# Fixed SBUF start alignment for the split float32r matmul operands

A Trainium2 kernel in Tile, reviewed for correctness before it was run.

## The reference

~~~python
import jax, jax.numpy as jnp
from jax import lax
import numpy as np
D_MODEL = 1024
BATCH = 1
SEQ = 512
DEPTH = 2
N_CONV_LAYERS = DEPTH // 2
N_ATTN_LAYERS = DEPTH - N_CONV_LAYERS
CONV_WIDTH = 3
HEAD_DIM = 64
N_HEADS = D_MODEL // HEAD_DIM
BRANCHES = ((128, 1), (512, 4), (2048, 16))
N_BRANCHES = len(BRANCHES)
Q_WIDTH = N_BRANCHES * N_HEADS * HEAD_DIM
D_FF = -(-8 * D_MODEL // (3 * 256)) * 256
ROPE_THETA = 10000.0
RMS_EPS = 1e-6
NEG_INF = -1e30
kernel_name = "yoco_shortconv_dilated_attention_trunk"
def rms_norm(x, g):
    xf = x.astype(jnp.float32)
    y = xf * lax.rsqrt(jnp.mean(xf * xf, axis=-1, keepdims=True) + RMS_EPS)
    return (y * g.astype(jnp.float32)).astype(x.dtype)
def rope(t, positions):
    half = HEAD_DIM // 2
    inv_freq = ROPE_THETA ** (-jnp.arange(half, dtype=jnp.float32) / half)
    ang = positions.astype(jnp.float32)[..., None] * inv_freq
    cos = jnp.cos(ang)[:, :, None, :]
    sin = jnp.sin(ang)[:, :, None, :]
    t1 = t[..., :half].astype(jnp.float32)
    t2 = t[..., half:].astype(jnp.float32)
    out = jnp.concatenate([t1 * cos - t2 * sin, t2 * cos + t1 * sin], axis=-1)
    return out.astype(t.dtype)
def short_conv_mixer(x, w_in, conv_w, w_out):
    b_gate, c_gate, h = jnp.split(x @ w_in, 3, axis=-1)
    u = c_gate * h
    rhs = conv_w[:, None, :].astype(u.dtype)
    conv = lax.conv_general_dilated(
        u, rhs, window_strides=(1,), padding=[(CONV_WIDTH - 1, 0)],
        dimension_numbers=("NWC", "WIO", "NWC"), feature_group_count=u.shape[-1])
    return (b_gate * conv) @ w_out
def swiglu(x, w_gate_up, w_down):
    g, u = jnp.split(x @ w_gate_up, 2, axis=-1)
    return (jax.nn.silu(g) * u) @ w_down
def dilated_branch(q, k, v, window, dilation):
    band = window // dilation
    B, S, H, Dh = q.shape
    chunk = dilation * band
    Sp = -(-S // chunk) * chunk
    nb = Sp // chunk
    pad = ((0, 0), (0, Sp - S), (0, 0), (0, 0))
    def to_blocks(t):
        t = jnp.pad(t, pad).reshape(B, nb, band, dilation, H, Dh)
        return t.transpose(0, 3, 4, 1, 2, 5)
    def with_prev(t):
        prev = jnp.pad(t, ((0, 0), (0, 0), (0, 0), (1, 0), (0, 0), (0, 0)))[:, :, :, :-1]
        return jnp.concatenate([prev, t], axis=4)
    qb = to_blocks(q * (HEAD_DIM ** -0.5))
    kk = with_prev(to_blocks(k))
    vv = with_prev(to_blocks(v))
    s = jnp.einsum("brhnqd,brhnkd->brhnqk", qb, kk).astype(jnp.float32)
    qi = jnp.arange(band)[:, None]
    kj = jnp.arange(2 * band)[None, :]
    dist = qi + band - kj
    in_band = (dist >= 0) & (dist <= band)
    has_prev = (kj >= band)[None] | (jnp.arange(nb)[:, None, None] > 0)
    mask = in_band[None] & has_prev
    s = jnp.where(mask, s, NEG_INF)
    m = jnp.max(s, axis=-1)
    p = jnp.exp(s - m[..., None])
    l = jnp.sum(p, axis=-1)
    o = jnp.einsum("brhnqk,brhnkd->brhnqd", p, vv.astype(jnp.float32)) / l[..., None]
    lse = m + jnp.log(l)
    o = o.transpose(0, 3, 4, 1, 2, 5).reshape(B, Sp, H, Dh)[:, :S]
    lse = lse.transpose(0, 3, 4, 1, 2).reshape(B, Sp, H)[:, :S]
    return o, lse
def dilated_attention_mixer(x, positions, k_sh, v_sh, w_q, w_o):
    B, S, _ = x.shape
    q = (x @ w_q).reshape(B, S, N_BRANCHES * N_HEADS, HEAD_DIM)
    q = rope(q, positions).reshape(B, S, N_BRANCHES, N_HEADS, HEAD_DIM)
    outs, lses = [], []
    for g, (window, dilation) in enumerate(BRANCHES):
        o, lse = dilated_branch(q[:, :, g], k_sh[:, :, g], v_sh[:, :, g], window, dilation)
        outs.append(o)
        lses.append(lse)
    wts = jax.nn.softmax(jnp.stack(lses, axis=0), axis=0)
    o = jnp.einsum("gbsh,gbshd->bshd", wts, jnp.stack(outs, axis=0))
    return o.astype(x.dtype).reshape(B, S, N_HEADS * HEAD_DIM) @ w_o
def shared_kv(h, positions, kv_norm, w_kv):
    B, S, _ = h.shape
    kv = (rms_norm(h, kv_norm) @ w_kv).reshape(B, S, 2, N_BRANCHES * N_HEADS, HEAD_DIM)
    k = rope(kv[:, :, 0], positions).reshape(B, S, N_BRANCHES, N_HEADS, HEAD_DIM)
    v = kv[:, :, 1].reshape(B, S, N_BRANCHES, N_HEADS, HEAD_DIM)
    return k, v
def setup_inputs(seed: int = 0) -> dict:
    key = jax.random.key(seed)
    ks = jax.random.split(key, 20)
    f32 = jnp.float32
    def w(k, shape, fan_in):
        return jax.random.normal(k, shape, f32) * (fan_in ** -0.5)
    def gain(k, shape):
        return 1.0 + 0.05 * jax.random.normal(k, shape, f32)
    x = jax.random.normal(ks[0], (BATCH, SEQ, D_MODEL), f32)
    offset = jax.random.randint(ks[1], (BATCH, 1), 0, 4096, dtype=jnp.int32)
    positions = offset + jnp.arange(SEQ, dtype=jnp.int32)[None, :]
    nA, nB = N_CONV_LAYERS, N_ATTN_LAYERS
    return {
        "x": x,
        "positions": positions,
        "mix_norm_pre": gain(ks[2], (DEPTH, D_MODEL)),
        "mix_norm_post": gain(ks[3], (DEPTH, D_MODEL)),
        "ffn_norm_pre": gain(ks[4], (DEPTH, D_MODEL)),
        "ffn_norm_post": gain(ks[5], (DEPTH, D_MODEL)),
        "ffn_w_gate_up": w(ks[6], (DEPTH, D_MODEL, 2 * D_FF), D_MODEL),
        "ffn_w_down": w(ks[7], (DEPTH, D_FF, D_MODEL), D_FF),
        "conv_w_in": w(ks[8], (nA, D_MODEL, 3 * D_MODEL), D_MODEL),
        "conv_w": w(ks[9], (nA, CONV_WIDTH, D_MODEL), CONV_WIDTH),
        "conv_w_out": w(ks[10], (nA, D_MODEL, D_MODEL), D_MODEL),
        "kv_norm": gain(ks[11], (D_MODEL,)),
        "w_kv": w(ks[12], (D_MODEL, 2 * Q_WIDTH), D_MODEL),
        "w_q": w(ks[13], (nB, D_MODEL, Q_WIDTH), D_MODEL),
        "w_o": w(ks[14], (nB, N_HEADS * HEAD_DIM, D_MODEL), N_HEADS * HEAD_DIM),
    }
def reference(x, positions, mix_norm_pre, mix_norm_post, ffn_norm_pre, ffn_norm_post,
              ffn_w_gate_up, ffn_w_down, conv_w_in, conv_w, conv_w_out,
              kv_norm, w_kv, w_q, w_o):
    h = x
    for layer in range(DEPTH):
        if layer == N_CONV_LAYERS:
            k_sh, v_sh = shared_kv(h, positions, kv_norm, w_kv)
        hn = rms_norm(h, mix_norm_pre[layer])
        if layer < N_CONV_LAYERS:
            y = short_conv_mixer(hn, conv_w_in[layer], conv_w[layer], conv_w_out[layer])
        else:
            j = layer - N_CONV_LAYERS
            y = dilated_attention_mixer(hn, positions, k_sh, v_sh, w_q[j], w_o[j])
        h = h + rms_norm(y, mix_norm_post[layer])
        f = swiglu(rms_norm(h, ffn_norm_pre[layer]), ffn_w_gate_up[layer], ffn_w_down[layer])
        h = h + rms_norm(f, ffn_norm_post[layer])
    return h
_drawn_inputs = setup_inputs
def setup_inputs(seed=0):
    import zlib
    import numpy as np
    out = dict(_drawn_inputs(seed))
    spreads = {}
    factors = {}
    for name, (base, spread) in spreads.items():
        noise = np.random.default_rng([zlib.crc32(name.encode()), seed]).standard_normal(out[name].shape)
        drawn = base * np.exp(spread * noise) if base else spread * noise
        out[name] = __import__('jax').numpy.asarray(drawn.astype(out[name].dtype))
    for name, factor in factors.items():
        out[name] = (out[name] * factor).astype(out[name].dtype)
    return out
~~~

## The kernel before

This version passed the check below.

~~~python
from contextlib import ExitStack, contextmanager, nullcontext
import concourse.bass as bass
import concourse.tile as tile
from concourse import mybir
from concourse._compat import with_exitstack
F32 = mybir.dt.float32
F32R = mybir.dt.float32r
BF16 = mybir.dt.bfloat16
I32 = mybir.dt.int32
U32 = mybir.dt.uint32
AF = mybir.ActivationFunctionType
ALU = mybir.AluOpType
P = 128
T = 512
NT = T // P
D = 1024
KT = D // P
DFF = 2816
NF = DFF // P
HD = 64
NH = 16
NB = 3
QW = NB * NH * HD
NG = 4
EPS = 1e-6
MAGIC = 12582912.0
RS = (27.0 / 1024.0) ** (1.0 / 15.0)
PI_IN = 3.1415925
TWO_PI = (6.28125, 0.0019350051879882812, 3.0199159819573507e-07)
@with_exitstack
def trunk(
    ctx: ExitStack,
    tc: tile.TileContext,
    x: bass.AP,
    positions: bass.AP,
    mix_norm_pre: bass.AP,
    mix_norm_post: bass.AP,
    ffn_norm_pre: bass.AP,
    ffn_norm_post: bass.AP,
    ffn_w_gate_up: bass.AP,
    ffn_w_down: bass.AP,
    conv_w_in: bass.AP,
    conv_w: bass.AP,
    conv_w_out: bass.AP,
    kv_norm: bass.AP,
    w_kv: bass.AP,
    w_q: bass.AP,
    w_o: bass.AP,
    consts: bass.AP,
    out: bass.AP,
):
    nc = tc.nc
    PSUM = bass.MemoryType.PSUM
    keep = ctx.enter_context(tc.tile_pool(name="keep", bufs=1))
    wp = ctx.enter_context(tc.tile_pool(name="wp", bufs=2))
    dram = ctx.enter_context(tc.tile_pool(name="dram", bufs=2, space=bass.MemoryType.DRAM))
    psum = ctx.enter_context(tc.tile_pool(name="psum", bufs=4, space=PSUM))
    h = keep.tile([P, NT, D], F32, name="h")
    ident = keep.tile([P, P], F32, name="ident")
    cst = keep.tile([P, 2 + 512], F32, name="cst")
    invf, sgn = cst[:, 0:1], cst[:, 1:2]
    maskA, maskB = cst[:, 2:258], cst[:, 258:514]
    xp = [keep.tile([P, KT * T], F32R, name=n) for n in ("xh", "xl")]
    xh, xl = (t.rearrange("p (t k n) -> p t k n", t=NT, n=P) for t in xp)
    zh, zl = (t.rearrange("p (k r j) -> p k r j", k=KT, r=4) for t in xp)
    TJ = P // 4
    cos = keep.tile([P, T], F32, name="cos")
    sin = keep.tile([P, T], F32, name="sin")
    rows = keep.tile([40, P], F32, name="rows")
    cols = keep.tile([P, 40], F32, name="cols")
    taps, gq, gkv = cols[:, 0:24], cols[:, 24:32], cols[:, 32:40]
    def bank(tag, name):
        return psum.tile([P, T], F32, tag=tag, name=name)
    def split(hi, lo, src):
        return [nc.scalar.copy(hi, src).ins,
                nc.vector.tensor_tensor(lo, src, hi.bitcast(F32), ALU.subtract).ins]
    latest = []
    def load(src, a, b):
        raw = wp.tile([P, a, b], F32, tag="raw", name="raw")
        latest[:] = [nc.sync.dma_start(raw, src).ins]
        return raw
    def parts(src, gain=None, pool=wp, bufs=6):
        _, a, b = src.shape
        wh = pool.tile([P, a, b], F32R, tag="wh", name="wh", bufs=bufs)
        wl = pool.tile([P, a, b], F32R, tag="wl", name="wl", bufs=bufs)
        if gain is not None:
            for i in range(0, a, a // 2):
                ks = slice(i, i + a // 2)
                g = gain[:, ks].rearrange("p (a x) -> p a x", x=1)
                nc.vector.tensor_tensor(
                    src[:, ks], src[:, ks], g.broadcast_to([P, a // 2, b]), ALU.mult)
        split(wh, wl, src)
        return wh, wl
    def load_cols(w, c0):
        return load(w[:, c0:c0 + 256].rearrange("(k p) n -> p k n", p=P), KT, 256)
    def feature_mm(jobs, t0, t1, attn):
        outs = []
        for ps, _ in jobs:
            if attn:
                ps = ps.rearrange("p (r j) -> p r j", r=4)[:, :, t0 * TJ:t1 * TJ]
            else:
                ps = ps[:, t0 * P:t1 * P].rearrange("p (t n) -> p t n", n=P)
            outs.append(ps)
        x = [z[:, :, :, t0 * TJ:t1 * TJ] for z in (zh, zl)] if attn else [
            z[:, t0:t1].rearrange("p t k n -> p k t n") for z in (xh, xl)]
        todo = [(k, p) for k in range(KT) for p in range(3)]
        if t1 - t0 < NT:
            todo.sort(key=lambda kp: kp[1])
        for i, (k, p) in enumerate(todo):
            for ps, (_, (wh, wl)) in zip(outs, jobs):
                nc.tensor.matmul(ps, (wh, wl, wh)[p][:, k, :], x[p == 2][:, k],
                                 start=i == 0, stop=i == len(todo) - 1)
    @contextmanager
    def behind(marks):
        with ExitStack() as stack:
            for m in marks:
                stack.enter_context(tc.issue_after(m))
            yield
    def feature_mms(makers, between=None, attn=False, marks=((), ())):
        half = NT // 2
        if between is None:
            pairs = [m() for m in makers]
            for i in range(0, len(pairs), 2):
                feature_mm(pairs[i:i + 2], 0, NT, attn)
            return [ps for ps, _ in pairs]
        pairs = []
        for i in range(len(makers)):
            if i % 2 == 0:
                with behind(marks[i // 2]):
                    pairs += [m() for m in makers[i:i + 2]]
            feature_mm([pairs[i]], 0, half, attn)
            for f in between[i]:
                f()
        for i in range(0, len(pairs), 2):
            feature_mm(pairs[i:i + 2], half, NT, attn)
        return [ps for ps, _ in pairs]
    def makers(tag, raw, gain=None):
        return [lambda j=j: (bank(tag, tag + "f"), parts(raw[:, :, j * P:(j + 1) * P], gain))
                for j in range(2)]
    def token_mm(outs, ah, al, wh, wl, first, last):
        for i, o in enumerate(outs):
            nc.tensor.matmul(o, ah, wh[i], start=first, stop=False)
        for i, o in enumerate(outs):
            nc.tensor.matmul(o, ah, wl[i], start=False, stop=False)
        for i, o in enumerate(outs):
            mm = nc.tensor.matmul(o, al, wh[i], start=False, stop=last)
        return mm.ins
    HALF = [slice(0, 512), slice(512, 1024)]
    def square(pool, y, ssq):
        junk = pool.tile([P, 512], BF16, tag="junk", name="junk")
        return nc.scalar.activation(
            junk, y, AF.Square, scale=1.0 / 32.0, accum_out=ssq).ins
    def rsqrt_mean(pool, ssq, tag, eng=nc.gpsimd):
        a = pool.tile([P, 1], F32, tag=tag + "a", name="a")
        eng.tensor_scalar(a, ssq[:, 0:1], EPS, ssq[:, 1:2], ALU.add, ALU.add)
        yi = pool.tile([P, 1], I32, tag=tag + "y", name="yi")
        eng.tensor_scalar(yi, a.bitcast(I32), -0.5, -553033664.0, ALU.mult, ALU.add)
        y = yi.bitcast(F32)
        t = pool.tile([P, 1], F32, tag=tag + "t", name="t")
        q = pool.tile([P, 1], F32, tag=tag + "q", name="q")
        eng.tensor_scalar(t, y, a, y, ALU.mult, ALU.mult)
        eng.tensor_scalar(q, t, -RS ** 2 * 10.0 / 3.0, t, ALU.add, ALU.mult)
        eng.tensor_scalar(y, q, RS ** 4 * 5.0, y, ALU.add, ALU.mult)
        eng.tensor_scalar(t, y, a, y, ALU.mult, ALU.mult)
        eng.tensor_scalar(y, t, -RS ** 10 * 64.0 / 3.0, y, ALU.add, ALU.mult)
        return y
    def row_gain(pool, g):
        t = pool.tile([P, D], F32, tag="grow", name="grow")
        with tc.issue_after(latest[0]):
            nc.sync.dma_start(t, g.partition_broadcast(P))
        return t
    def norm_x(pool, tt, gain, eng=nc.gpsimd):
        ssq = pool.tile([P, 2], F32, tag="ssx", name="ssx")
        for i, c in enumerate(HALF):
            square(pool, h[:, tt, c], ssq[:, i:i + 1])
        hn = pool.tile([P, D], F32, tag="hg", name="hn", bufs=3)
        r = rsqrt_mean(pool, ssq, "x", eng)
        for i, c in enumerate(HALF):
            if gain is None:
                nc.vector.tensor_scalar(hn[:, c], h[:, tt, c], r, None, ALU.mult)
            else:
                g = gain[i] if isinstance(gain, list) else gain[:, c]
                nc.vector.scalar_tensor_tensor(hn[:, c], h[:, tt, c], r, g, ALU.mult, ALU.mult)
        return hn
    def to_x(tt, hn, attn=False):
        for i, c in enumerate(HALF):
            ps = bank(("mm", "at")[i], "tr").rearrange("p (k t) -> p k t", t=P)
            for k in range(4):
                nc.tensor.transpose(ps[:, k, :], hn[:, c][:, k * P:(k + 1) * P], ident)
            ks = slice(4 * i, 4 * i + 4)
            if attn:
                js = slice(tt * TJ, tt * TJ + TJ)
                ps = ps.rearrange("p k (j r) -> p k r j", r=4)
                split(zh[:, ks, :, js], zl[:, ks, :, js], ps)
            else:
                marks = split(xh[:, tt, ks, :], xl[:, tt, ks, :], ps)
        return None if attn else marks
    class Next:
        def __init__(self, pool, ys, gpost, gpre, n=0):
            self.pool, self.ys, self.n = pool, ys, n
            self.gpost, self.gpre = (g if g is None else row_gain(pool, g) for g in (gpost, gpre))
            self.hn, self.ssq, self.yg, self.marks = {}, {}, {}, {}
        def add(self, tt, n, eng=nc.gpsimd):
            y, c = self.ys[tt][n], HALF[n]
            if n == 0:
                self.ssq[tt] = self.pool.tile([P, 2], F32, tag="ssn", name="ssn")
                self.yg[tt] = self.pool.tile([P, D], F32, tag="hg", name="yg", bufs=3)
            yg = self.yg[tt]
            marks = [square(self.pool, y, self.ssq[tt][:, n:n + 1]),
                     nc.vector.tensor_tensor(yg[:, c], y, self.gpost[:, c], ALU.mult).ins]
            if n == 1:
                self.marks[tt] = marks
                r = rsqrt_mean(self.pool, self.ssq[tt], "n", eng)
                for c in HALF:
                    nc.vector.scalar_tensor_tensor(
                        h[:, tt, c], yg[:, c], r, h[:, tt, c], ALU.mult, ALU.add)
        def norm(self, tt):
            self.hn[tt] = norm_x(self.pool, tt, self.gpre)
        def x(self, tt):
            to_x(tt, self.hn.pop(tt), self.gpre is None)
        def after_half(self, tt, n):
            self.add(tt, n)
            if n == 1:
                self.norm(tt)
            if tt >= 2 and n == self.n:
                self.x(tt - 2)
        def rest(self):
            return {"between": [[], [lambda: self.x(2)], [], [lambda: self.x(3)]],
                    "marks": [self.marks[0], ()]}
    ahead = []
    def in_turn():
        return tc.issue_after(ahead[0]) if ahead else nullcontext()
    def down(apool, act, w, held_pool, after):
        nk = len(act)
        ys = [[bank("mm", f"y{tt}a"), bank("at", f"y{tt}b")] for tt in range(NT)]
        tail = 6
        held = []
        after = after(ys)
        def step(k, tt, a, w, ns=(0, 1)):
            ts = slice(tt * P, (tt + 1) * P)
            wh, wl = w
            return token_mm(
                [ys[tt][n] for n in ns], a[0][:, ts], a[1][:, ts],
                [wh[:, 0, HALF[n]] for n in ns], [wl[:, 0, HALF[n]] for n in ns],
                k == 0, k == nk - 1)
        for k in range(nk):
            if k % 2 == 0:
                raw = load(w[k * P:(k + 2) * P, :].rearrange("(j p) n -> p j n", p=P), 2, D)
            if k == nk - tail:
                hp = held_pool()
            if nk - tail <= k < nk - 4:
                pool, wk = hp, parts(raw[:, k % 2:k % 2 + 1, :], None, hp, tail - 4)
            else:
                pool, wk = apool, parts(raw[:, k % 2:k % 2 + 1, :])
            bufs = tail - 4 if pool is not apool else 4
            ah = pool.tile([P, T], F32R, tag="ah", name="ah", bufs=bufs)
            al = pool.tile([P, T], F32R, tag="al", name="al", bufs=bufs)
            split(ah, al, act[k])
            if k < nk - tail:
                for tt in range(NT):
                    step(k, tt, (ah, al), wk)
            else:
                held.append((k, (ah, al), wk))
        for tt in range(NT):
            for n in range(2):
                with in_turn():
                    for k, a, wk in held:
                        mark = step(k, tt, a, wk, (n,))
                    ahead[:] = [mark]
                with in_turn():
                    after.after_half(tt, n)
        return after
    def ffn(layer, pending, after):
        w = ffn_w_gate_up[layer]
        with ExitStack() as phase:
            apool = phase.enter_context(tc.tile_pool(name=f"a{layer}", bufs=4))
            act = []
            for n, bufs in ((1, NF - 12), (0, 12)):
                actp = tc.tile_pool(name=f"act{layer}{n}", bufs=1)
                stack = phase.enter_context(ExitStack())
                pool = stack.enter_context(actp)
                act = [pool.tile([P, T], F32, tag=f"act{k}", name="act")
                       for k in range(bufs)] + act
            for c in range(NF // 2):
                rg = load_cols(w, c * 256)
                ru = load_cols(w, DFF + c * 256)
                mg, mu = makers("mm", rg), makers("at", ru)
                ps = feature_mms(
                    [mg[0], mu[0], mg[1], mu[1]], **(pending.rest() if c == 0 else {}))
                for j in range(2):
                    s = apool.tile([P, T], F32, tag="silu", name="s", bufs=2)
                    nc.scalar.activation(s, ps[2 * j], AF.Silu)
                    nc.vector.tensor_tensor(act[2 * c + j], ps[2 * j + 1], s, ALU.mult)
            def held_pool():
                stack.close()
                return stack.enter_context(tc.tile_pool(name=f"held{layer}", bufs=2))
            return down(apool, act, ffn_w_down[layer], held_pool, after)
    def norm_pool(stack, n):
        return stack.enter_context(tc.tile_pool(name=f"norm{n}", bufs=2, side="right"))
    norm0 = ctx.enter_context(ExitStack())
    with ExitStack() as phase:
        npool = norm_pool(norm0, 0)
        apool = phase.enter_context(tc.tile_pool(name="ac", bufs=4))
        cp = phase.enter_context(tc.tile_pool(name="conv", bufs=1))
        act = [cp.tile([P, T], F32, name=f"conv{k}") for k in range(KT)]
        stack = phase.enter_context(ExitStack())
        up = stack.enter_context(tc.tile_pool(name="u", bufs=1))
        us = [up.tile([P, T + 2], F32, name=f"u{k}") for k in range(4)]
        angles = [up.tile([P, T], F32, name=f"angle{k}") for k in range(4)]
        w = conv_w_in[0]
        first = []
        g0 = npool.tile([1, D], F32, tag="grow", name="g0")
        ones = keep.tile([1, P], F32, name="ones")
        nc.vector.memset(ones, 1.0)
        for tt in range(NT):
            nc.sync.dma_start(h[:, tt, :], x[0, tt * P:(tt + 1) * P, :])
            if tt == 0:
                nc.sync.dma_start(g0, mix_norm_pre[0:1, :])
                nc.sync.dma_start(ident, consts[:, 0:P])
            if tt == 1:
                first.append(load_cols(w, D))
        nc.sync.dma_start(rows[0:24, :], conv_w[0].rearrange("j (c p) -> (j c) p", p=P))
        nc.sync.dma_start(rows[24:32, :], mix_norm_pre[1].rearrange("(c p) -> c p", p=P))
        nc.sync.dma_start(rows[32:40, :], kv_norm.rearrange("(c p) -> c p", p=P))
        zeros = npool.tile([P, T], BF16, tag="zeros", name="zeros", bufs=1)
        nc.vector.memset(zeros, 0.0)
        idle = bank("at", "idle")
        def warm(n):
            for _ in range(n):
                mark = nc.tensor.matmul(idle, zeros[:, 0:P], zeros, start=True, stop=True).ins
            return mark
        with tc.issue_after(warm(8)):
            gain0 = [bank("mm", "g0a"), bank("at", "g0b")]
            for g, c in zip(gain0, HALF):
                mark = nc.tensor.matmul(g, ones, g0[:, c], start=True, stop=True).ins
        with tc.issue_after(mark):
            mark = warm(1)
        hn0 = [norm_x(npool, tt, gain0, nc.vector) for tt in range(2)]
        with tc.issue_after(mark):
            for tt in range(2):
                marks0 = to_x(tt, hn0[tt])
        def x0(tt):
            with behind(marks0):
                hn = norm_x(npool, tt, gain0)
            to_x(tt, hn)
        for c in range(KT // 2):
            rc = first.pop() if first else load_cols(w, D + c * 256)
            rv = load_cols(w, 2 * D + c * 256)
            *pc, pv0, pv1 = feature_mms(
                makers("mm", rc) + makers("at", rv),
                [[], [lambda: x0(2)], [lambda: x0(3)], []] if c == 0 else None,
                marks=[(), marks0])
            pv = pv0, pv1
            if c == 0:
                ps = bank("mm", "colps")
                nc.tensor.transpose(ps[:, 0:40], rows, ident[0:40, 0:40])
                nc.vector.tensor_copy(cols, ps[:, 0:40])
                for u in us:
                    nc.vector.memset(u[:, 0:2], 0.0)
            rb = load_cols(w, c * 256)
            pb = feature_mms(makers("at", rb))
            for j in range(2):
                k = 2 * c + j
                u = us[k % 4]
                cs = apool.tile([P, T], F32, tag="silu", name="cs", bufs=2)
                nc.scalar.copy(cs, pc[j])
                nc.vector.tensor_tensor(u[:, 2:T + 2], pv[j], cs, ALU.mult)
                acc = act[k]
                nc.vector.tensor_scalar(acc, u[:, 0:T], taps[:, k:k + 1], None, ALU.mult)
                for s in (1, 2):
                    nc.vector.scalar_tensor_tensor(
                        acc, u[:, s:s + T], taps[:, 8 * s + k:8 * s + k + 1], acc,
                        ALU.mult, ALU.add)
                mark = nc.vector.tensor_tensor(acc, pb[j], acc, ALU.mult)
            if c == 0:
                posi = angles[0].bitcast(I32)
                with tc.issue_after(latest[0]):
                    nc.sync.dma_start(cst, consts[:, P:])
                    nc.sync.dma_start(posi, positions[0].partition_broadcast(P))
                ang, n, r = angles[1:4]
                with tc.issue_after(mark.ins):
                    nc.vector.tensor_copy(
                        n.rearrange("p (r j) -> p r j", r=4),
                        posi.rearrange("p (j r) -> p r j", r=4))
                    nc.vector.tensor_scalar(ang, n, invf, None, ALU.mult)
                    for dst, turn in ((sin, 0.0), (cos, 0.25)):
                        nc.vector.tensor_scalar(
                            n, ang, 0.15915494309189535, turn, ALU.mult, ALU.add)
                        nc.vector.tensor_scalar(n, n, MAGIC, -MAGIC, ALU.add, ALU.add)
                        nc.vector.scalar_tensor_tensor(r, n, -TWO_PI[0], ang, ALU.mult, ALU.add)
                        nc.vector.scalar_tensor_tensor(r, n, -TWO_PI[1], r, ALU.mult, ALU.add)
                        nc.vector.scalar_tensor_tensor(r, n, -TWO_PI[2], r, ALU.mult, ALU.add)
                        if turn:
                            nc.vector.tensor_scalar(r, r, 1.5707963267948966, None, ALU.add)
                        nc.vector.tensor_scalar(r, r, -PI_IN, PI_IN, ALU.max, ALU.min)
                        nc.scalar.activation(dst, r, AF.Sin)
                    nc.vector.tensor_scalar(sin, sin, sgn, None, ALU.mult)
        stack.close()
        pending = down(
            apool, act, conv_w_out[0],
            lambda: phase.enter_context(tc.tile_pool(name="heldc", bufs=2)),
            lambda ys: Next(npool, ys, mix_norm_post[0], ffn_norm_pre[0]))
    pending = ffn(0, pending, lambda ys: Next(npool, ys, ffn_norm_post[0], None))
    ys = [[None, None] for _ in range(NT)]
    ws = []
    def load_wo(n, *where):
        for c in range(2):
            raw = load(w_o[0][c * 512:(c + 1) * 512, HALF[n]].rearrange(
                "(j p) n -> p j n", p=P), 4, 512)
            for j in range(2):
                ws.append(parts(raw[:, 2 * j:2 * j + 2, :], None, *where))
    def wo_step(k, tt, n):
        wh, wl = ws[4 * n + k // 2]
        return token_mm([ys[tt][n]], xh[:, tt, k, :], xl[:, tt, k, :],
                        [wh[:, k % 2, :]], [wl[:, k % 2, :]], k == 0, k == KT - 1)
    with ExitStack() as inner:
        qkp = inner.enter_context(tc.tile_pool(name="qk", bufs=12))
        tp = inner.enter_context(tc.tile_pool(name="t", bufs=4))
        sp = inner.enter_context(tc.tile_pool(name="s", bufs=1))
        op = inner.enter_context(tc.tile_pool(name="o", bufs=1))
        vp = inner.enter_context(tc.tile_pool(name="v", bufs=1))
        pp = None
        O = op.tile([P, 6, T], F32, name="O")
        def rope(ps, name, g):
            dst = qkp.tile([P, T], F32, tag="qk", name=name)
            sw = tp.tile([P, T], F32, tag="t", name="sw")
            to = "p (b r j) -> p r b j" if g == 0 else "p (r b j) -> p r b j"
            d, w = (z.rearrange(to, r=4, b=NT) for z in (dst, sw))
            y, co, si = (z.rearrange("p (r b j) -> p r b j", r=4, b=NT) for z in (ps, cos, sin))
            for s in range(0, P, 64):
                nc.scalar.copy(w[s:s + 32], y[s + 32:s + 64])
                nc.scalar.copy(w[s + 32:s + 64], y[s:s + 32])
            nc.vector.tensor_tensor(d, y, co, ALU.mult)
            nc.vector.tensor_tensor(w, w, si, ALU.mult)
            nc.vector.tensor_tensor(dst, dst, sw, ALU.add)
            return dst
        def rope_mms(g, i, rest, fill):
            c0 = g * NH * HD + i * 256
            d = []
            ms = []
            for src, gain in ((w_q[0], gq), (w_kv, gkv)):
                tag = "at" if ms and rest else "mm"
                ms += makers(tag, load_cols(src, c0), gain)
                if not rest:
                    d += [rope(ps, f"qk{g}", g) for ps in feature_mms(ms[-2:], None, True)]
                    fill()
            if rest:
                d = [rope(ps, f"qk{g}", g) for ps in feature_mms(ms, attn=True, **rest)]
            return d[0:2], d[2:4]
        def cols0(b):
            return (0, 128) if b == 0 else (256 * b - 128, 256)
        class Heads:
            def __init__(self, i, qk):
                self.i, self.qk = i, qk
                self.pt = [pp.tile([P, 4, (896, 1024)[part]], F32, tag=f"p{part}", name=f"p{part}")
                           for part in range(2)]
                self.st = [sp.tile([P, NT, 4, 2], F32, tag=f"st{part}", name=f"st{part}")
                           for part in range(2)]
                self.vs, self.fs, self.flight, self.o = [], [], [], {}
            def p(self, part, hh, b):
                lo, n = cols0(b) if part == 0 else (256 * b, 256)
                return self.pt[part][:, hh, lo:lo + n]
            def scores(self, part, pr, b2):
                st = self.st[part]
                ps = [bank("at", "s").rearrange("p (b k) -> p b k", b=2) for _ in range(2)]
                for b in (b2, b2 + 1):
                    for e in range(2):
                        if part == 0 and b + e == 0:
                            continue
                        q, k = self.qk[e + 1 if part else 0]
                        kb = b if part else b - 1 + e
                        for h2 in range(2):
                            rw = slice(64 * h2, 64 * h2 + 64)
                            nc.tensor.matmul(
                                ps[h2][:, b - b2, e * P:(e + 1) * P],
                                q[pr][rw, b * P:(b + 1) * P], k[pr][rw, kb * P:(kb + 1) * P],
                                start=True, stop=True)
                    lo = 128 if part == 0 and b == 0 else 0
                    mask = (maskA, maskB)[part]
                    for h2 in range(2):
                        hh = 2 * pr + h2
                        nc.vector.tensor_tensor_reduce(
                            self.p(part, hh, b), ps[h2][:, b - b2, lo:], mask[:, lo:],
                            1.0, -3.0e38, ALU.add, ALU.max, st[:, b, hh, 0:1])
                if b2 == 0:
                    return
                for hh in (2 * pr, 2 * pr + 1):
                    nm = sp.tile([P, NT], F32, tag="nm", name="nm", bufs=4)
                    nc.vector.tensor_scalar(nm, st[:, :, hh, 0], -0.125, None, ALU.mult)
                    for b in range(NT):
                        p = self.p(part, hh, b)
                        nc.scalar.activation(p, p, AF.Exp, bias=nm[:, b:b + 1], scale=0.125,
                                             accum_out=st[:, b, hh, 1:2])
            def factors(self):
                other = []
                flat = [st.rearrange("p b h x -> p b (h x)") for st in self.st]
                ots = [sp.tile([P, NT, 4, 2], F32, tag=f"ot{n}", name=f"ot{n}") for n in range(2)]
                oflat = [o.rearrange("p b h x -> p b (h x)") for o in ots]
                bounce = [dram.tile([T, 8], F32, tag=f"d{n}", name=f"d{n}") for n in range(2)]
                tiles = [d.rearrange("(r b j) x -> r j b x", r=4, b=NT) for d in bounce]
                rows = [d.rearrange("(r p) x -> p r x", p=P) for d in bounce]
                for r in range(4):
                    nc.gpsimd.dma_start(tiles[0][r], flat[0][r * TJ:(r + 1) * TJ])
                nc.gpsimd.dma_start(rows[1], flat[1])
                for r in range(4):
                    nc.gpsimd.dma_start(oflat[0][r * TJ:(r + 1) * TJ], tiles[1][r])
                nc.gpsimd.dma_start(oflat[1], rows[0])
                for part in range(2):
                    a, b = self.st[part], ots[part]
                    ma, la, mb, lb = a[:, :, :, 0], a[:, :, :, 1], b[:, :, :, 0], b[:, :, :, 1]
                    mx = sp.tile([P, NT, 4], F32, tag="mx", name="mx", bufs=2)
                    ea = sp.tile([P, NT, 4], F32, tag="ea", name="ea", bufs=2)
                    eb = sp.tile([P, NT, 4], F32, tag="eb", name="eb", bufs=2)
                    f = sp.tile([P, NT, 4], F32, tag=f"f{part}", name=f"f{part}", bufs=2)
                    nc.vector.tensor_tensor(mx, ma, mb, ALU.max)
                    nc.vector.tensor_tensor(ea, ma, mx, ALU.subtract)
                    nc.vector.tensor_tensor(eb, mb, mx, ALU.subtract)
                    nc.scalar.activation(ea, ea, AF.Exp, scale=0.125)
                    nc.scalar.activation(eb, eb, AF.Exp, scale=0.125)
                    nc.vector.tensor_tensor(f, ea, la, ALU.mult)
                    nc.vector.tensor_tensor(eb, eb, lb, ALU.mult)
                    nc.vector.tensor_tensor(f, f, eb, ALU.add)
                    nc.vector.reciprocal(f, f)
                    nc.vector.tensor_tensor(f, f, ea, ALU.mult)
                    self.fs.append(f)
            def values(self, g):
                raw = load_cols(w_kv, QW + g * NH * HD + self.i * 256)
                w = [parts(raw[:, 4 * j:4 * j + 4, :], gkv[:, 4 * j:4 * j + 4]) for j in range(2)]
                v = vp.tile([P, NT, 256], F32, tag=f"v{g}", name=f"v{g}")
                self.vs.append(v)
                ps = [bank("mm", "vps").rearrange("p (b k) -> p b k", b=2) for _ in range(2)]
                def piece(n):
                    for k in range(KT):
                        wh, wl = (x[:, k % 4, :] for x in w[k // 4])
                        for p in range(3):
                            for m in range(2):
                                nc.tensor.matmul(
                                    ps[m][:, n, :], (zh, zh, zl)[p][:, k, 2 * m + n],
                                    (wh, wl, wh)[p],
                                    start=k == 0 and p == 0, stop=k == KT - 1 and p == 2)
                    if n:
                        for m in range(2):
                            rs = slice(2 * m, 2 * m + 2)
                            if g:
                                nc.scalar.copy(v[:, rs, :], ps[m])
                                continue
                            for r in (2 * m, 2 * m + 1):
                                for b in range(NT):
                                    nc.scalar.copy(
                                        v[r * TJ:(r + 1) * TJ, b, :],
                                        ps[m][b * TJ:(b + 1) * TJ, r - 2 * m, :])
                return [lambda: piece(0), lambda: piece(1)]
            def transposed(self, pr, part, hh, b2):
                trf = bank("at", "tr")
                tr = trf.rearrange("p (b k) -> p b k", b=2)
                trs = tp.tile([P, 2, 256], F32, tag="t", name="trs")
                lo0 = 128 if part == 0 and b2 == 0 else 0
                for b in (b2, b2 + 1):
                    lo = 128 if part == 0 and b == 0 else 0
                    p = self.p(part, hh, b)
                    nc.vector.tensor_scalar(
                        p, p, self.fs[part][:, b, hh:hh + 1], None, ALU.mult)
                    for e in range(lo, 256, P):
                        nc.tensor.transpose(
                            tr[:, b - b2, e:e + P], p[:, e - lo:e - lo + P], ident)
                nc.scalar.copy(trs.rearrange("p a b -> p (a b)")[:, lo0:], trf[:, lo0:])
                return trs
            def times_v(self, pr, part, b2, trs):
                new = pr not in self.o
                if new:
                    self.o[pr] = bank("at", "o")
                o = self.o[pr]
                mark = None
                for b in (b2, b2 + 1):
                    for e in range(2):
                        if part == 0 and b + e == 0:
                            continue
                        for hh in range(2):
                            orow = slice(64 * hh, 64 * hh + 64)
                            vcol = slice(128 * pr + 64 * hh, 128 * pr + 64 * hh + 64)
                            v = self.vs[1 + e][:, b, vcol] if part else self.vs[0][:, b - 1 + e, vcol]
                            out = o[orow].rearrange("p (r j) -> p r j", r=4)
                            rhs = trs[hh][:, b - b2, e * P:(e + 1) * P]
                            if part == 0:
                                out = out[:, :, b * TJ:(b + 1) * TJ]
                                rhs = rhs.rearrange("p (r j) -> p r j", r=4)
                            else:
                                out = out[:, b]
                            first = new and b == 0 and e == 0
                            with tc.issue_after(mark) if mark else nullcontext():
                                m = nc.tensor.matmul(
                                    out, v, rhs, start=first, stop=part == 0 and e == 1,
                                    skip_group_check=True).ins
                            if first:
                                mark = m
                if part == 1 or b2 == 0:
                    return
                k = 2 * self.i + pr
                if k < 6:
                    nc.scalar.copy(O[:, k, :], o)
                else:
                    heads_x(k, o)
            def units(self):
                def unit(pr, part, b2):
                    self.flight.append(((pr, part, b2), [
                        self.transposed(pr, part, hh, b2) for hh in (2 * pr, 2 * pr + 1)]))
                    if len(self.flight) > 1:
                        self.rest()
                return [lambda a=(pr, part, b2): unit(*a)
                        for pr in range(2) for part in (1, 0) for b2 in (0, 2)] + [self.rest]
            def rest(self):
                what, trs = self.flight.pop(0)
                self.times_v(*what, trs)
        def heads_x(k, o):
            split(xh[:, :, k, :].rearrange("p t (j r) -> p t j r", r=4),
                  xl[:, :, k, :].rearrange("p t (j r) -> p t j r", r=4),
                  o.rearrange("p (r t j) -> p t j r", r=4, t=NT))
        todo = []
        def fill():
            for f in todo[:2]:
                f()
            del todo[:2]
        for i in range(NG):
            qk = [rope_mms(g, i, pending.rest() if i == 0 and g == 0 else {}, fill)
                  for g in range(NB)]
            for f in todo:
                f()
            if pp is None:
                norm0.close()
                pp = inner.enter_context(tc.tile_pool(name="p", bufs=1))
            heads = Heads(i, qk)
            todo = [lambda a=(part, pr, b2): heads.scores(*a)
                    for part in range(2) for pr in range(2) for b2 in (0, 2)]
            for g in range(NB):
                for piece in heads.values(g):
                    piece()
                    fill()
            heads.factors()
            todo = heads.units()
        load_wo(0)
        for k in range(6):
            heads_x(k, O[:, k, :])
        for tt in range(NT):
            ys[tt][0] = bank("mm", f"y{tt}")
        steps = [(k, tt) for k in range(6) for tt in range(NT)]
        for n, f in enumerate(todo):
            for s in steps[3 * n:3 * n + 3]:
                wo_step(*s, 0)
            f()
    with ExitStack() as phase:
        npool = norm_pool(phase, 1)
        wo = phase.enter_context(ExitStack())
        wop = wo.enter_context(tc.tile_pool(name="wo", bufs=4))
        pending = Next(npool, ys, mix_norm_post[1], ffn_norm_pre[1], 1)
        load_wo(1, wop, 4)
        for tt in range(NT):
            ys[tt][1] = bank("at", f"y{tt}")
        tail = 7, 0
        for n in range(2):
            for k in range((6, 0)[n], tail[n]):
                for tt in range(NT):
                    wo_step(k, tt, n)
        for tt in range(NT):
            for n in range(2):
                with in_turn():
                    for k in range(tail[n], KT):
                        mark = wo_step(k, tt, n)
                    ahead[:] = [mark]
                with in_turn():
                    pending.after_half(tt, n)
        wo.close()
        class Last(Next):
            def after_half(self, tt, n):
                self.add(tt, n, nc.vector if tt == NT - 1 else nc.gpsimd)
                if n == 1:
                    for c in HALF:
                        nc.sync.dma_start(out[0, tt * P:(tt + 1) * P, c], h[:, tt, c])
        ffn(1, pending, lambda ys: Last(npool, ys, ffn_norm_post[1], None))
_INS = ["x", "positions", "mix_norm_pre", "mix_norm_post", "ffn_norm_pre", "ffn_norm_post",
        "ffn_w_gate_up", "ffn_w_down", "conv_w_in", "conv_w", "conv_w_out", "kv_norm",
        "w_kv", "w_q", "w_o"]
def _consts():
    import numpy as np
    neg = np.float32(-1e30)
    p = np.arange(P)
    c = np.zeros((P, 130 + 512), np.float32)
    c[:, 0:128] = np.eye(P, dtype=np.float32)
    half = HD // 2
    c[:, 128] = (10000.0 ** (-(np.arange(half, dtype=np.float32)) / np.float32(half))).astype(np.float32)[p % half]
    c[:, 129] = np.where(p % HD < half, -1.0, 1.0)
    q, k = p[:, None], p[None, :]
    tq, tk = (4 * (z % 32) + z // 32 for z in (q, k))
    c[:, 130:258] = np.where(tk >= tq, 0, neg)
    c[:, 258:386] = np.where(tk <= tq, 0, neg)
    c[:, 386:514] = np.where(k <= q, 0, neg)
    c[:, 514:642] = np.where((k <= q) & (k % 4 == q % 4), 0, neg)
    return c
def kernel(**inputs):
    import numpy as np
    import concourse.bacc as bacc
    from concourse.bass_utils import run_bass_kernel_spmd
    nc = bacc.Bacc("TRN2", target_bir_lowering=False, num_devices=1)
    arrays, args = {}, []
    given = {n: np.ascontiguousarray(inputs[n]) for n in _INS}
    given["consts"] = _consts()
    for name, a in given.items():
        arrays[f"in_{name}"] = a
        args.append(nc.dram_tensor(f"in_{name}", a.shape, mybir.dt.from_np(a.dtype), kind="ExternalInput").ap())
    args.append(nc.dram_tensor("out_0", (1, T, D), F32, kind="ExternalOutput").ap())
    with tile.TileContext(nc, schedule_with_timeline_sim=True) as tc:
        trunk(tc, *args)
    r = run_bass_kernel_spmd(nc, [arrays], core_ids=[0])
    return r.results[0]["out_0"]
~~~

## The change

The change makes the high and low float32r halves of every main projection operand start on a 512-byte boundary of the partition. This covers the transposed activations `xh`/`xl`, the weight parts `wh`/`wl` and the down-projection activations `ah`/`al`. A constant `LINE = 512` is passed as `align_bytes` to their `tile()` calls. Shapes, tags, buffer counts, instruction order and arithmetic are left as they were.

~~~diff
--- before.py
+++ after.py
@@ -22,8 +22,9 @@
 NB = 3
 QW = NB * NH * HD
 NG = 4
 EPS = 1e-6
+LINE = 512
 MAGIC = 12582912.0
 RS = (27.0 / 1024.0) ** (1.0 / 15.0)
 PI_IN = 3.1415925
 TWO_PI = (6.28125, 0.0019350051879882812, 3.0199159819573507e-07)
@@ -59,9 +60,9 @@
     ident = keep.tile([P, P], F32, name="ident")
     cst = keep.tile([P, 2 + 512], F32, name="cst")
     invf, sgn = cst[:, 0:1], cst[:, 1:2]
     maskA, maskB = cst[:, 2:258], cst[:, 258:514]
-    xp = [keep.tile([P, KT * T], F32R, name=n) for n in ("xh", "xl")]
+    xp = [keep.tile([P, KT * T], F32R, name=n, align_bytes=LINE) for n in ("xh", "xl")]
     xh, xl = (t.rearrange("p (t k n) -> p t k n", t=NT, n=P) for t in xp)
     zh, zl = (t.rearrange("p (k r j) -> p k r j", k=KT, r=4) for t in xp)
     TJ = P // 4
     cos = keep.tile([P, T], F32, name="cos")
@@ -80,10 +81,10 @@
         latest[:] = [nc.sync.dma_start(raw, src).ins]
         return raw
     def parts(src, gain=None, pool=wp, bufs=6):
         _, a, b = src.shape
-        wh = pool.tile([P, a, b], F32R, tag="wh", name="wh", bufs=bufs)
-        wl = pool.tile([P, a, b], F32R, tag="wl", name="wl", bufs=bufs)
+        wh = pool.tile([P, a, b], F32R, tag="wh", name="wh", bufs=bufs, align_bytes=LINE)
+        wl = pool.tile([P, a, b], F32R, tag="wl", name="wl", bufs=bufs, align_bytes=LINE)
         if gain is not None:
             for i in range(0, a, a // 2):
                 ks = slice(i, i + a // 2)
                 g = gain[:, ks].rearrange("p (a x) -> p a x", x=1)
@@ -252,10 +253,10 @@
                 pool, wk = hp, parts(raw[:, k % 2:k % 2 + 1, :], None, hp, tail - 4)
             else:
                 pool, wk = apool, parts(raw[:, k % 2:k % 2 + 1, :])
             bufs = tail - 4 if pool is not apool else 4
-            ah = pool.tile([P, T], F32R, tag="ah", name="ah", bufs=bufs)
-            al = pool.tile([P, T], F32R, tag="al", name="al", bufs=bufs)
+            ah = pool.tile([P, T], F32R, tag="ah", name="ah", bufs=bufs, align_bytes=LINE)
+            al = pool.tile([P, T], F32R, tag="al", name="al", bufs=bufs, align_bytes=LINE)
             split(ah, al, act[k])
             if k < nk - tail:
                 for tt in range(NT):
                     step(k, tt, (ah, al), wk)
~~~

## The check

The check is the build for the chip, then a run in the instruction-level simulator with its race detector on. The run must end, and the outputs must be finite and agree with the reference within bounds. The ways it can end:

A. it passes
B. a data race: two accesses to the same memory (SBUF, PSUM or DRAM) that nothing orders, a PSUM bank conflict among them
C. a semaphore race: a wait that different increments can meet, or an increment or clear that is not ordered with a wait and can change what the wait sees
D. deadlock or hang: instructions wait on each other for ever, whether the build finds the cycle, the simulator stops, or the run times out
E. NaN or inf turns up in an output or on the way
F. wrong values: finite, but they differ from the reference by more than the check allows
G. a read of memory that was never written or still holds another tile's data, or an access out of bounds
H. the build refuses the kernel: no space, an operand or instruction that the hardware rules do not allow, or a check of the builder such as low-precision accumulation
I. the chip stops the program with an error

## The review, before the run

**What moves.** Only addresses move. No instruction, access pattern, tag, `bufs` count or `issue_after` edge is edited, so the earlier version's ordering carries over.

**Ordering and slots, safe.**
- - `raw` (2), `wh`/`wl` (6 in `wp`), `ah`/`al` (4, or 2 in the held pool) and the PSUM tags `mm`/`at` (4 each, 8 banks) keep their counts. No new slot deadlock follows.
- Tile generates the waits from tile accesses and pool releases. A shifted start does not remove an edge.
- PSUM and the DRAM bounce tiles are untouched.

**Views, layout and numerics, safe.**
- The aligned tiles are 16384, 4096 or 2048 bytes per partition, all multiples of 512. Slots of one tag stay contiguous and `rearrange` views do not change.
- `xp` is still allocated whole, so `xh`/`zh` still alias as before.
- Every write still comes from `split`, so there is no unwritten read and no numeric change.

**Least trusted: SBUF space.** The Trainium skill's page "SBUF — State Buffer" gives about 208 KiB usable per partition, 212992 bytes. The count below rounds each tile to 32 bytes.

- `keep` before: `h` 16384, `ident` 512, `cst` 2056→2080, `xh`+`xl` 32768, `cos`+`sin` 4096, `rows` 512, `cols` 160, `ones` 512. Total 57024.
- `wp` before: `raw` 2×8192, `wh` and `wl` 6×4096 each. Total 65536, ending at 122560.
- After: `cst` ends at 18976, so `xh` moves to 19456, a gap of 480. `keep` ends at 57504. `raw` ends at 73888, so `wh` moves to 74240, a gap of 352. `wp` ends at 123392. The cost is 832 bytes for the whole kernel.

**Conv phase.** 123392 + `ac` 20480 + `conv` 16384 + `u` 16512 = 176768. It fits under the right-side norm pool.

**First FFN.**
- Left side: 123392 + apool 20480 (`silu` 4096, `ah`/`al` 16384) + 22 act tiles 45056 = 188928.
- `norm0` is still open on the right: `grow` 8192, `hg` 12288, `junk` 2048, `zeros` 1024, plus ten tags of small tiles × 2 × 32 = 640. Total 24192, so it starts at 188800.
- The sides overlap by 128 bytes. Before the change the left side ended at 188096, with 704 bytes free.
- The held pool (24576) exactly replaces the twelve released act tiles, so it reaches the same 188928.
- A few const bytes at the bottom of SBUF would be absorbed by the gap before `xh` and do not rescue it.

**Attention.** `qk` 24576, `t` 8192, `s` 1280, `O` 12288, `v` 12288, `p` 30720 total 89344. The end is 212736, which leaves 256 bytes. `norm0.close()` runs before `p` opens.

**Second FFN.** `norm1` has no `zeros` tile and is 23168 bytes, starting at 189824. The left end 188928 fits. The `wo` pool (32768) is closed before this phase opens its pools.

**Doubt.** The shortfall is only 128 bytes. It disappears if small tiles are packed tighter than 32 bytes per slot, if aligned tags are laid out first, or if alignment is relative to the pool base. Then the change is harmless and passes. If `tile()` does not take `align_bytes`, the build also refuses the kernel.

**Chances.** A 0.37, B 0.01, C 0.005, D 0.02, E 0.005, F 0.01, G 0.01, H 0.565, I 0.005.

Forecast: H

## The result

The version was refused by the build.

~~~text
ValueError: Not enough space for pool "heldc" with 25.875 kb per partition, max_allocated=0 in MemoryType.SB. There was 25.71875 kb per partition left
  Pool allocated at kernel.py:402
  line 712, in kernel: trunk(tc, *args)
~~~

## The repair

A later version passed the same check. Against the failing version:

~~~diff
--- before.py
+++ after.py
@@ -23,7 +23,7 @@
 QW = NB * NH * HD
 NG = 4
 EPS = 1e-6
-LINE = 512
+LINE = 256
 MAGIC = 12582912.0
 RS = (27.0 / 1024.0) ** (1.0 / 15.0)
 PI_IN = 3.1415925
@@ -56,19 +56,18 @@
     wp = ctx.enter_context(tc.tile_pool(name="wp", bufs=2))
     dram = ctx.enter_context(tc.tile_pool(name="dram", bufs=2, space=bass.MemoryType.DRAM))
     psum = ctx.enter_context(tc.tile_pool(name="psum", bufs=4, space=PSUM))
-    h = keep.tile([P, NT, D], F32, name="h")
-    ident = keep.tile([P, P], F32, name="ident")
-    cst = keep.tile([P, 2 + 512], F32, name="cst")
-    invf, sgn = cst[:, 0:1], cst[:, 1:2]
-    maskA, maskB = cst[:, 2:258], cst[:, 258:514]
     xp = [keep.tile([P, KT * T], F32R, name=n, align_bytes=LINE) for n in ("xh", "xl")]
     xh, xl = (t.rearrange("p (t k n) -> p t k n", t=NT, n=P) for t in xp)
     zh, zl = (t.rearrange("p (k r j) -> p k r j", k=KT, r=4) for t in xp)
     TJ = P // 4
+    h = keep.tile([P, NT, D], F32, name="h")
+    ident = keep.tile([P, P], F32, name="ident")
+    cst = keep.tile([P, 576], F32, name="cst")
+    invf, sgn = cst[:, 0:1], cst[:, 1:2]
+    maskA, maskB = cst[:, 2:258], cst[:, 258:514]
     cos = keep.tile([P, T], F32, name="cos")
     sin = keep.tile([P, T], F32, name="sin")
-    rows = keep.tile([40, P], F32, name="rows")
-    cols = keep.tile([P, 40], F32, name="cols")
+    cols = keep.tile([P, 64], F32, name="cols")
     taps, gq, gkv = cols[:, 0:24], cols[:, 24:32], cols[:, 32:40]
     def bank(tag, name):
         return psum.tile([P, T], F32, tag=tag, name=name)
@@ -311,7 +310,8 @@
         w = conv_w_in[0]
         first = []
         g0 = npool.tile([1, D], F32, tag="grow", name="g0")
-        ones = keep.tile([1, P], F32, name="ones")
+        ones = up.tile([1, P], F32, name="ones")
+        rows = up.tile([40, P], F32, name="rows")
         nc.vector.memset(ones, 1.0)
         for tt in range(NT):
             nc.sync.dma_start(h[:, tt, :], x[0, tt * P:(tt + 1) * P, :])
@@ -323,7 +323,7 @@
         nc.sync.dma_start(rows[0:24, :], conv_w[0].rearrange("j (c p) -> (j c) p", p=P))
         nc.sync.dma_start(rows[24:32, :], mix_norm_pre[1].rearrange("(c p) -> c p", p=P))
         nc.sync.dma_start(rows[32:40, :], kv_norm.rearrange("(c p) -> c p", p=P))
-        zeros = npool.tile([P, T], BF16, tag="zeros", name="zeros", bufs=1)
+        zeros = up.tile([P, T], BF16, name="zeros")
         nc.vector.memset(zeros, 0.0)
         idle = bank("at", "idle")
         def warm(n):
@@ -355,7 +355,7 @@
             if c == 0:
                 ps = bank("mm", "colps")
                 nc.tensor.transpose(ps[:, 0:40], rows, ident[0:40, 0:40])
-                nc.vector.tensor_copy(cols, ps[:, 0:40])
+                nc.vector.tensor_copy(cols[:, 0:40], ps[:, 0:40])
                 for u in us:
                     nc.vector.memset(u[:, 0:2], 0.0)
             rb = load_cols(w, c * 256)
@@ -376,7 +376,7 @@
             if c == 0:
                 posi = angles[0].bitcast(I32)
                 with tc.issue_after(latest[0]):
-                    nc.sync.dma_start(cst, consts[:, P:])
+                    nc.sync.dma_start(cst[:, 0:514], consts[:, P:])
                     nc.sync.dma_start(posi, positions[0].partition_broadcast(P))
                 ang, n, r = angles[1:4]
                 with tc.issue_after(mark.ins):
~~~

## Which parts matter

Each of these was run through the same check:

- the repair without its part at lines 59 to 63 (from `h = keep.tile([P, NT, D], F32, name="h")`) of the failing version: passed the check
- only the part of the repair at lines 26 to 26 (from `LINE = 512`) of the failing version: was refused by the build ("ValueError: Not enough space for pool "act00" with 24 kb per partition, max_allocated=0 in MemoryType.SB. There was 23.21875 kb per partition left /   Pool allocated at kernel.py:282 /   line 712, in kernel: trunk(tc, *args)")
- only the part of the repair at lines 314 to 314 (from `ones = keep.tile([1, P], F32, name="ones")`) of the failing version: was refused by the build ("ValueError: Not enough space for pool "act00" with 24 kb per partition, max_allocated=0 in MemoryType.SB. There was 22.21875 kb per partition left /   Pool allocated at kernel.py:282 /   line 713, in kernel: trunk(tc, *args)")
- only the part of the repair at lines 326 to 326 (from `zeros = npool.tile([P, T], BF16, tag="zeros", name="zeros", bufs=1)`) of the failing version: was refused by the build ("ValueError: Not enough space for pool "act00" with 24 kb per partition, max_allocated=0 in MemoryType.SB. There was 22.71875 kb per partition left /   Pool allocated at kernel.py:282 /   line 712, in kernel: trunk(tc, *args)")
- the repair without its part at lines 26 to 26 (from `LINE = 512`) of the failing version: was refused by the build ("ValueError: Not enough space for pool "act00" with 24 kb per partition, max_allocated=0 in MemoryType.SB. There was 23.40625 kb per partition left /   Pool allocated at kernel.py:281 /   line 712, in kernel: trunk(tc, *args)")
- the repair without its part at lines 326 to 326 (from `zeros = npool.tile([P, T], BF16, tag="zeros", name="zeros", bufs=1)`) of the failing version: was refused by the build ("ValueError: Not enough space for pool "act00" with 24 kb per partition, max_allocated=0 in MemoryType.SB. There was 23.90625 kb per partition left /   Pool allocated at kernel.py:281 /   line 712, in kernel: trunk(tc, *args)")

## Why

The build ran out of SBUF space per partition. `align_bytes=LINE` at 512 makes the builder reserve more than the gaps that alignment opens.

**The charge.** `heldc` holds four tags, `wh`, `wl`, `ah` and `al`, with 2 buffers each. Its data is 2 × (4096 + 4096 + 2048 + 2048) = 24576 bytes, or 24 kb. The message says 25.875 kb, or 26496 bytes. The extra 1920 bytes are 4 × 480, which is 512 − 32 for each aligned tag.

**The space left.** The same charge applies to pools already open when `heldc` is requested:
- `keep`: 57024 + 2 × 480 = 57984
- `wp`: 65536 + 960 = 66496
- `ac`: 20480 + 960 = 21440
- `conv`: 16384, with no aligned tag
- `norm0` on the right: 24192

They total 186496. From 212992 that leaves 26496, and the message says 25.71875 kb, or 26336. So 160 bytes are missing from this count, and the pool is refused 160 bytes short. `u` does not count, because `stack.close()` runs before `down`.

The five refused part runs confirm the model. At `act00` it leaves 23936, 22912, 23424, 24128 and 24640 bytes, in the order listed. The tool reports 23776, 22752, 23264, 23968 and 24480, always 160 less. No run shows where those 160 bytes go.

**More than one pool was over.** By the same count less the 160 bytes, as in the figures below, the failing version has 22240 bytes for `act00`, which needs 24576, and would need 26496 for `held0` in the same place. Attention would be 992 bytes over. Any such refusal was hidden behind `heldc`; none was run for this exact version.

**What the repair does.**
- `LINE = 256` cuts the charge to 224 per tag. That saves 6 × 256 = 1536 bytes in the open pools and 1024 in each held pool. Alone it gets past `heldc` and fails at `act00`. The repair without it also fails there, 608 bytes short.
- `zeros = up.tile(...)` takes 1024 bytes out of `norm0`. Without it the repair is refused at `act00`, 96 bytes short. Alone it is not enough.
- `ones` and `rows` move from `keep` to `up`, which saves 1024. The part at line 314 alone, which by the count frees only the 512 bytes of `ones` because the `rows` line in `keep` still stands, fails at `act00`. The repair without both moves was not run. By the count it would leave `act00` 96 bytes short.

All three tiles are used only in the conv phase's opening work, up to the `c == 0` trip, before `stack.close()`. The shorter lifetime therefore removes the load from later phases. This is a cure of the space fault, not a silenced check, though the alignment kept is 256 bytes and not 512. By the count `held0` then needs 25472 bytes and has 25504, a margin of 32.

**What is not part of the cure.** The repair without its part at lines 59 to 63 passed, so deleting the old `h`, `ident` and `cst` lines before `xp` is not needed. By the diff the new lines after `xp` are another part, so that run still had them; the run with `LINE` alone, which has the old order, fits the same count. That fits a charge made per tag wherever the tile stands. The larger `cst` (576) and `cols` (64) cost 320 bytes, and the slices `cst[:, 0:514]` and `cols[:, 0:40]` only follow from them.

**Not settled.** The runs show the size of the charge. They do not show the allocator code behind it, nor whether 512-byte alignment could be kept with other savings.

## On a chip

No program is produced, so nothing reaches a chip, and only the builder objects. The limit it guards is real: the Trainium skill's page "SBUF — State Buffer" gives about 208 KiB usable per partition on trn2. The 480 bytes per tag, by contrast, are the builder's own reservation, inferred from its messages, and no chip rule shown asks for them.

## The review in hindsight

The letter was right, and so was the decisive step: summing both sides of SBUF per phase and finding the margin too thin for the padding. The pool and the size were wrong.

The review charged real address gaps, "a gap of 480" and "a gap of 352", and concluded "The cost is 832 bytes for the whole kernel." It assumed without a check that a pool's reserved size grows only by the gap at its actual start. The builder's figures show 480 bytes for each aligned tag, so 1920 in `keep` and `wp` together and 960 more in `ac`.

"The held pool (24576) exactly replaces the twelve released act tiles" fails for the same reason. The pool has four aligned tags and by the count would be reserved at 26496, as `heldc` was.

The conv line, "123392 + `ac` 20480 + `conv` 16384 + `u` 16512", stops at `u` and never counts `heldc`. `down` opens that pool after `stack.close()`, and it is the one refused. The code shows the larger pool before any run: the lambda passed to `down` opens `heldc`, larger than the `u` pool it follows. On the review's own figures it would still have fitted, ending at 184832 against 188800, so the per-tag charge together with the unexplained 160 bytes is what turns that omission into a fault. Attention, given 256 bytes of slack, would be 992 over by the per-tag charge and the unexplained 160 bytes.

The forecast therefore rested on a 128-byte overlap at `act00`, where the shortfall by the count under Why is 2336.

## What to carry to other kernels

When a change adds alignment to tiles, budget the padding for every aligned tag in every pool, not only the gaps that the final addresses would show: here each tag cost the alignment less 32 bytes. Recount every phase, including pools opened late inside a helper after another pool closes, because those can be the tightest. The build reports only the first pool that does not fit, so several edits may be needed before it passes. Moving start-up tiles from a long-lived pool to a short-lived one frees space in the later phases that the long-lived pool spans; check that every use of the tiles comes before the short-lived pool closes, and recount that pool's own phase.
